# A change to a kernel

A Trainium2 kernel in Tile. Each change is traced through the code before it is run; then its result is given, and at the end why.

## The inputs

From the reference program:

~~~python
D_MODEL = 2048
BATCH = 1
SEQ = 256
DEPTH = 1
DEC_BATCH = 8
DEC_SEQ = 4
PAST_LEN = 2048
PAGE_SIZE = 128
D_CONV = D_MODEL // 2
CONV_A_WIDTH = 3
N_HEADS = 8
HEAD_DIM = 128
D_GDN = N_HEADS * HEAD_DIM
GDN_CONV_WIDTH = 4
CHUNK = 64
D_FF = 4 * D_MODEL
ALPHA = (2 * DEPTH) ** 0.25
BETA_INIT = (8 * DEPTH) ** -0.25
LN_EPS = 1e-5
NORM_EPS = 1e-6
SPLITS = (D_CONV, D_CONV, D_CONV, D_GDN, D_GDN, D_GDN, D_GDN, N_HEADS, N_HEADS, D_MODEL, D_MODEL)
D_PROJ = sum(SPLITS)
kernel_name = 'hybrid_shortconv_gdn_deepnorm_step'
_drawn_inputs = setup_inputs
def setup_inputs(seed: int = 0) -> dict:
    key = jax.random.key(seed)
    ks = jax.random.split(key, 24)
    f32 = jnp.float32
    nrm = lambda k, shape, s: jax.random.normal(k, shape, f32) * s
    col_scale = jnp.concatenate([
        jnp.ones((2 * D_CONV,), f32), jnp.full((D_CONV,), BETA_INIT, f32),
        jnp.ones((2 * D_GDN,), f32), jnp.full((D_GDN,), BETA_INIT, f32),
        jnp.ones((D_GDN + 2 * N_HEADS + 2 * D_MODEL,), f32)])
    dt = jnp.exp(jax.random.uniform(ks[5], (DEPTH, N_HEADS), f32, np.log(1e-3), np.log(1e-1)))
    return {
        'x_prompt': nrm(ks[0], (BATCH, SEQ, D_MODEL), 1.0),
        'x_sample': nrm(ks[1], (DEC_BATCH, DEC_SEQ, D_MODEL), 1.0),
        'state_conv_a': nrm(ks[2], (DEPTH, DEC_BATCH, CONV_A_WIDTH - 1, D_CONV), 1.0),
        'state_gdn_conv': nrm(ks[3], (DEPTH, DEC_BATCH, GDN_CONV_WIDTH - 1, 3 * D_GDN), 1.0),
        'state_gdn': nrm(ks[4], (DEPTH, DEC_BATCH, N_HEADS, HEAD_DIM, HEAD_DIM), 0.1),
        'w_in': nrm(ks[6], (DEPTH, D_MODEL, D_PROJ), D_MODEL ** -0.5) * col_scale,
        'conv_a_w': nrm(ks[7], (DEPTH, CONV_A_WIDTH, D_CONV), CONV_A_WIDTH ** -0.5),
        'gdn_conv_w': nrm(ks[8], (DEPTH, GDN_CONV_WIDTH, 3 * D_GDN), GDN_CONV_WIDTH ** -0.5),
        'a_log': jnp.log(jax.random.uniform(ks[9], (DEPTH, N_HEADS), f32, 1.0, 16.0)),
        'dt_bias': dt + jnp.log(-jnp.expm1(-dt)),
        'gdn_norm_w': 1.0 + nrm(ks[10], (DEPTH, HEAD_DIM), 0.02),
        'w_a_out': nrm(ks[11], (DEPTH, D_CONV, D_MODEL), BETA_INIT * D_CONV ** -0.5),
        'w_b_out': nrm(ks[12], (DEPTH, D_GDN, D_MODEL), BETA_INIT * D_GDN ** -0.5),
        'w_o': nrm(ks[13], (DEPTH, D_MODEL, D_MODEL), BETA_INIT * D_MODEL ** -0.5),
        'ln1_g': 1.0 + nrm(ks[14], (DEPTH, D_MODEL), 0.02),
        'ln1_b': nrm(ks[15], (DEPTH, D_MODEL), 0.02),
        'w_up': nrm(ks[16], (DEPTH, D_MODEL, D_FF), BETA_INIT * D_MODEL ** -0.5),
        'w_down': nrm(ks[17], (DEPTH, D_FF, D_MODEL), BETA_INIT * D_FF ** -0.5),
        'ln2_g': 1.0 + nrm(ks[18], (DEPTH, D_MODEL), 0.02),
        'ln2_b': nrm(ks[19], (DEPTH, D_MODEL), 0.02),
    }
def setup_inputs(seed=0):
    import zlib
    import numpy as np
    out = dict(_drawn_inputs(seed))
    spreads = {}
    factors = {'gdn_norm_w': 32.5, 'ln1_g': 7.372, 'ln1_b': 7.294, 'ln2_g': 8.091, 'ln2_b': 8.28}
    for name, (base, spread) in spreads.items():
        noise = np.random.default_rng([zlib.crc32(name.encode()), seed]).standard_normal(out[name].shape)
        drawn = base * np.exp(spread * noise) if base else spread * noise
        out[name] = __import__('jax').numpy.asarray(drawn.astype(out[name].dtype))
    for name, factor in factors.items():
        out[name] = (out[name] * factor).astype(out[name].dtype)
    return out
~~~

## The kernel

This version passes the check below. Parts that the changes do not touch are left out, as marked.

~~~python
from contextlib import ExitStack
import numpy as np
import concourse.bass as bass
import concourse.tile as tile
from concourse import mybir
from concourse._compat import with_exitstack
F32 = mybir.dt.float32
F32R = mybir.dt.float32r
I32 = mybir.dt.int32
AF = mybir.ActivationFunctionType
ALU = mybir.AluOpType
PSUM = bass.MemoryType.PSUM
P = 128
D = 2048
NP_ = 256
NS = 32
NT = NP_ + NS
NX = NT + 2
KT = D // P
H = 8
DFF = 8192
ALPHA = 2.0 ** 0.25
LN_EPS = 1e-5
NORM_EPS = 1e-6
INV_D = 1.0 / D
C_GB, C_GC, C_H, C_Q, C_K, C_V, C_Z, C_BA, C_MA, C_MB = (
    0, 1024, 2048, 3072, 4096, 5120, 6144, 7168, 7184, 9232)
GW = 256
KB = 4
AHEAD = 3
def _constants():
# ... lines 32 to 34 left out
    f["ident"] = k == m
    f["lcum"] = (k <= m) & (k // 64 == m // 64)
    f["lrem"] = (k > m) & (k // 64 == m // 64)
    f["ones"] = np.ones((P, P))
    f["hm"] = k // 64 == m // 64
# ... lines 40 to 48 left out
    inb = (ks >= 0) & (ks // 4 == mt // 4)
    f["lcums"] = inb & (ks <= mt)
    f["lrems"] = inb & (ks > mt)
    f["lsp"] = ks == mt
    same = k // 4 == m // 4
    f["l4"] = same & (k <= m)
    f["mbias4"] = np.where(same & (k <= m), 0.0, -1e30)
    f["mask1s"] = same & (k % 2 == 0) & (m == k + 1)
    f["sel"] = (k // 32) == (np.arange(8)[None, :] % 4)
    f["bm3"] = (ks >= 0) & (ks // 4 == np.arange(8)[None, :])
    f["bmask"] = (k % 32) // 4 == np.arange(8)[None, :]
    f["hmask"] = (k // 64) == np.arange(2)[None, :]
    offs, cols, o = {}, [], 0
    f["quart"] = (k % 32 == m % 32) * 0.25
    f["rowhi"] = np.isin(k, (0, 2, 3)) * 1.0
    f["rowlo"] = np.isin(k, (1, 4)) * 1.0
    early = ("lcum", "lrem", "lcums", "lrems", "lsp", "bm3", "hmask")
    late = ("quart", "rowhi", "rowlo")
    for n, a in [(n, a) for n, a in f.items() if n not in early + late] + [(n, f[n]) for n in early + late]:
        if n in (early[0], late[0]):
            offs["early" if n == early[0] else "late"] = o
        a = np.broadcast_to(np.asarray(a, np.float32), (P, a.shape[1]))
        offs[n] = (o, o + a.shape[1])
        o += a.shape[1]
        cols.append(a)
    fm = np.ascontiguousarray(np.concatenate(cols, 1), dtype=np.float32)
    g = {}
    j = k % 64
    for s in (8, 16, 32):
        g[s] = (j // (2 * s) == i // (2 * s)) & ((j // s) % 2 == 0) & ((i // s) % 2 == 1)
    g["s"] = same & ((k // 2) % 2 == 0) & ((m // 2) % 2 == 1)
    io, cols, o = {}, [], 0
    for n, a in g.items():
        io[n] = (o, o + a.shape[1])
        o += a.shape[1]
        cols.append(np.asarray(a, np.int32))
    im = np.ascontiguousarray(np.concatenate(cols, 1), dtype=np.int32)
    return fm, offs, im, io
CF, CF_AT, CI, CI_AT = _constants()
@with_exitstack
def hybrid_kernel(ctx: ExitStack, tc: tile.TileContext, A):
    nc = tc.nc
    ctx.enter_context(tc.manual_schedule())
    def pool(name, bufs=1, **kw):
        return ctx.enter_context(tc.tile_pool(name=name, bufs=bufs, **kw))
    cp = pool("cp")
    wp = pool("wp", 4)
    xp = pool("xp")
# ... lines 97 to 99 left out
    counter = [0]
    def nm(s):
        counter[0] += 1
        return f"{s}{counter[0]}"
    def gtile():
        n = nm("g")
        return gp.tile([P, 512], F32, tag="g", name=n)
    def bc(ap, n):
        sh = list(ap.shape)
        return ap.unsqueeze(len(sh)).to_broadcast(sh + [n])
    def bmid(ap, n):
        sh = list(ap.shape)
        return ap.unsqueeze(1).to_broadcast([sh[0], n] + sh[1:])
    act, dve, pe, gps, sp = nc.scalar, nc.vector, nc.tensor, nc.gpsimd, nc.sync
    def tt(out, a, b, op):
        dve.tensor_tensor(out=out, in0=a, in1=b, op=op)
    def stt(out, a, s, b, o0, o1):
        dve.scalar_tensor_tensor(out=out, in0=a, scalar=s, in1=b, op0=o0, op1=o1)
    MUL, ADD, SUB, MIN, MAX = ALU.mult, ALU.add, ALU.subtract, ALU.min, ALU.max
    w_in = A["w_in"][0]
    blocks = []
    def add_group(W, col0, row0, nk, acts, evac, width=NT):
        gi = dict(W=W, col0=col0, acts=acts, evac=evac, width=width)
        for j in range(nk // KB):
            blocks.append((gi, row0 + j * KB * P, j * KB, j == 0, j == nk // KB - 1))
    raw, his, los = {}, {}, {}
    due = {}
    fill = []
    def at(i, f):
        due.setdefault(i, []).append(f)
    def load(i):
        if i >= len(blocks):
            return
        gi, r0, k0, _, _ = blocks[i]
        t = wp.tile([P, KB, GW], F32, tag="raw", name=nm("raw"))
        sp.dma_start(t, gi["W"][r0:r0 + KB * P, gi["col0"]:gi["col0"] + GW]
                     .rearrange("(k p) c -> p k c", p=P))
        raw[i] = t
    def split_hi(i, step=KB):
        if i < len(blocks):
            his[i] = wp.tile([P, KB, GW], F32R, tag="hi", name=nm("hi"))
            for k in range(0, KB, step):
                act.copy(his[i][:, k:k + step], raw[i][:, k:k + step])
    def split_lo(i, step=KB):
        if i < len(blocks):
            los[i] = wp.tile([P, KB, GW], F32R, tag="lo", name=nm("lo"))
            r = raw.pop(i)
            for k in range(0, KB, step):
                tt(los[i][:, k:k + step], r[:, k:k + step], his[i][:, k:k + step], SUB)
    def matmuls(i):
        gi, r0, k0, first, last = blocks[i]
        if first:
            gi["ps"] = acp.tile([P, 2, 512], F32, tag="acc", name=nm("acc"))
# ... lines 153 to 156 left out
        for k in range(KB):
            for t in range(2):
# ... lines 159 to 163 left out
                en = last and k == KB - 1
                pe.matmul(o, wh, xh_, start=st, stop=False)
                pe.matmul(o, wh, xl_, start=False, stop=False)
                pe.matmul(o, wl, xh_, start=False, stop=en)
                if fill:
                    fill.pop(0)()
        if last:
            for n, f in enumerate(gi["evac"]):
                at(i + 1 + n, lambda f=f: f(ps))
    NE, NL = CF_AT["early"], CF_AT["late"]
    cf = cp.tile([P, NE], F32, name="cf")
    ci = cp.tile([P, CI.shape[1]], I32, name="ci")
    ao0 = ap_.tile([P, 2, H, NT], F32, tag="ao", name="ao0").rearrange("p a h t -> p (a h t)")
    cfe = ao0[:, 0:NL - NE]
    ph = {}
    def cst(n):
        a, b = CF_AT[n]
        if a >= NL:
            return ph["late"][:, a - NL:b - NL]
        return cf[:, a:b] if a < NE else cfe[:, a - NE:b - NE]
    def msk(n):
        a, b = CI_AT[n]
        return ci[:, a:b]
    ident = cst("ident")
    ones = cst("ones")
    xh = xp.tile([P, KT, NT], F32R, tag="XH", name="xh")
    xl = xp.tile([P, KT, NT], F32R, tag="XL", name="xl")
    hw = cp.tile([P, 24, 28], F32, name="hw")
    hwa = cp.tile([P, 8, 19], F32, name="hwa")
    lnp = cp.tile([P, 33], F32, name="lnp")
    wbar = ao0[:, 1024:1024 + 16 * KT].rearrange("p (k c) -> p k c", c=16)
    arow = cp.tile([P, 2, 8], F32, name="arow")
    epsc = cp.tile([P, 3], F32, name="epsc")
    stB = cp.tile([P, 24, 27], F32, name="stB")
    stA = cp.tile([P, 8, 18], F32, name="stA")
    gd = {}
    acts_x = lambda: (xh, xl)
    hooks = {}
    def conv_evac(sec, G, p):
        def piece(t):
            hh = 2 * p + t
            ti = sec * 8 + 4 * G + hh
            tl = {}
            def f(ps):
                gpool = gd["pool"]
                w1 = gpool.tile([P, 640], F32, tag="w1", name=nm("w1"), bufs=2)
                pad, cv = w1[:, 0:320], w1[:, 320:640]
                tl["cv"] = cv
                sm = pad[:, 259:315].rearrange("p (b s) -> p b s", s=7)
                gps.memset(pad[:, 0:3], 0.0)
                gps.tensor_copy(sm[:, :, 0:3], hw[:, ti, 0:24].rearrange("p (b j) -> p b j", j=3))
                act.copy(pad[:, 3:259], ps[:, t, 0:NP_])
                act.copy(sm[:, :, 3:7], ps[:, t, NP_:NT].rearrange("p (b s) -> p b s", s=4))
                c = cv[:, 0:312]
                dve.tensor_scalar(out=c, in0=pad[:, 0:312], scalar1=hw[:, ti, 24:25], scalar2=None, op0=MUL)
                for j in range(1, 4):
                    stt(c, pad[:, j:j + 312], hw[:, ti, 24 + j:25 + j], c, MUL, ADD)
                gps.tensor_copy(stB[:, ti, :].rearrange("p (g j) -> p g j", j=3),
                                pad[:, 256:319].rearrange("p (g s) -> p g s", s=7)[:, :, 0:3])
            def f2(ps):
                cv = tl["cv"]
                cs = cv[:, 259:315].rearrange("p (b s) -> p b s", s=7)[:, :, 0:4]
                if sec == 2:
                    act.activation(gd["v", G][:, hh // 2, :, hh % 2, :],
                                   cv[:, 0:NP_].rearrange("p (c x) -> p c x", c=4), AF.Silu)
                    act.activation(gd["vs", G][:, hh], cs, AF.Silu)
                else:
                    side_ = hh % 2 if sec == 1 else 1 - hh % 2
                    act.activation(gd["kq", G][:, hh, :, side_, :],
                                   cv[:, 0:NP_].rearrange("p (c x) -> p c x", c=4), AF.Silu)
                    act.activation(gd["kqs", G][:, 1 - sec, hh], cs, AF.Silu)
            return f, f2
        (a0, a1), (b0, b1) = piece(0), piece(1)
        def last(ps):
            a1(ps)
            b1(ps)
        return [a0, b0, last]
    mark = {}
    for G in range(2):
# ... lines 243 to 247 left out
    def h_evac(p):
        def f(ps):
            hs = gd["pool"].tile([P, 2, NT], F32, tag="hs", name=nm("hs"))
            act.copy(hs, ps[:, :, 0:NT])
            gd["hs"] = hs
        return [f]
    def gc_evac(p):
        def f(ps):
            pool_ = gd["pool"]
            pc, cc = (pool_.tile([P, 640], F32, tag="w1", name=nm("w1"), bufs=2).rearrange("p (t c) -> p t c", t=2)
                      for _ in range(2))
            gd["pc"], gd["cc"] = pc, cc
            hs = gd["hs"]
            gps.memset(pc[:, :, 0:2], 0.0)
            tt(pc[:, :, 2:258], ps[:, :, 0:NP_], hs[:, :, 0:NP_], MUL)
            for t in range(2):
                sm = pc[:, t, 258:306].rearrange("p (b s) -> p b s", s=6)
                gps.tensor_copy(sm[:, :, 0:2], hwa[:, 2 * p + t, 0:16].rearrange("p (b j) -> p b j", j=2))
                tt(sm[:, :, 2:6], ps[:, t, NP_:NT].rearrange("p (b s) -> p b s", s=4),
                   hs[:, t, NP_:NT].rearrange("p (b s) -> p b s", s=4), MUL)
        def f2(ps):
            pc, cc = gd["pc"], gd["cc"]
            for t in range(2):
                ti = 2 * p + t
                c = cc[:, t, 0:304]
                dve.tensor_scalar(out=c, in0=pc[:, t, 0:304], scalar1=hwa[:, ti, 16:17], scalar2=None, op0=MUL)
                for j in range(1, 3):
                    stt(c, pc[:, t, j:j + 304], hwa[:, ti, 16 + j:17 + j], c, MUL, ADD)
                gps.tensor_copy(stA[:, ti, :].rearrange("p (g j) -> p g j", j=2),
                                pc[:, t, 256:310].rearrange("p (g s) -> p g s", s=6)[:, :, 0:2])
        return [f, f2]
    def gb_evac(p):
        def f(ps):
            cc = gd["cc"]
            tt(gd["ao"][:, 0, 2 * p:2 * p + 2, 0:NP_], ps[:, :, 0:NP_], cc[:, :, 0:NP_], MUL)
            for t in range(2):
                tt(gd["ao"][:, 0, 2 * p + t, NP_:NT].rearrange("p (b s) -> p b s", s=4),
                   ps[:, t, NP_:NT].rearrange("p (b s) -> p b s", s=4),
                   cc[:, t, 258:306].rearrange("p (b s) -> p b s", s=6)[:, :, 0:4], MUL)
        return [f]
# ... lines 288 to 292 left out
    def z_evac(p):
        def f(ps):
            sz = gd["pool"].tile([P, 2, NT], F32, tag="hs", name=nm("sz"))
            act.activation(sz, ps[:, :, 0:NT], AF.Silu)
            o = gd["ao"][:, 1, 2 * p:2 * p + 2, :]
            stt(o, sz, lnp[:, 32:33], o, MUL, MUL)
        return [f]
# ... lines 300 to 303 left out
    def sig_evac(ps):
        sg = ph["pool"].tile([P, 2, NT], F32, tag="sg", name=nm("sg"), bufs=2)
        act.activation(sg, ps[:, :, 0:NT], AF.Sigmoid)
        ph["sg"] = sg
    def ya_evac(p):
        def f(ps):
            tt(ph["mg"][:, 2 * p:2 * p + 2, :], ps[:, :, 0:NT], ph["sg"], MUL)
        return [f]
    def yb_evac(p):
        def f(ps):
            if p == 0:
                ph["mh"] = ph["pool"].tile([P, KT, NT], F32R, tag="R1", name="mh")
                ph["ml"] = ph["pool"].tile([P, KT, NT], F32R, tag="R2", name="ml")
            s = slice(2 * p, 2 * p + 2)
            t = ph["pool"].tile([P, 2, NT], F32, tag="yt", name=nm("yt"), bufs=2)
            tt(t, ps[:, :, 0:NT], ph["sg"], MUL)
            tt(t, t, ph["mg"][:, s, :], ADD)
            act.copy(ph["mh"][:, s, :], t)
            tt(ph["ml"][:, s, :], t, ph["mh"][:, s, :], SUB)
        return [f]
# ... lines 324 to 329 left out
    def wo_evac(p):
        q = slice(2 * p, 2 * p + 2)
        def resid(ps):
            pl = ph["pool"]
            if p == 0:
                ph["dl"] = pl.tile([P, KT, NX], F32R, tag="R3", name="dl")
                ph["dh"] = pl.tile([P, KT, NX], F32R, tag="R4", name="dh")
                t = ap_.tile([P, 2, H, NT], F32, tag="ao", name="lns").rearrange("p a h t -> p (a h) t")
# ... lines 338 to 343 left out
            ph["s"] = pl.tile([P, 2, NT], F32, tag="yt", name=nm("s"), bufs=2)
# ... lines 345 to 349 left out
        def shift(ps):
            cps = gtile()
            dd = ph["s"]
            pe.matmul(cps[:, 0:NT], ones, dd[:, 0, :], start=True, stop=False)
            pe.matmul(cps[:, 0:NT], ones, dd[:, 1, :], start=False, stop=True)
            act.mul(ph["c"], cps[:, 0:NT], 1.0 / 256)
            tt(dd, dd, bmid(ph["c"], 2), SUB)
        def scaled(ps):
            dd, qa, da = ph["s"], ph["qa"], ph["da"]
            sd = ph["pool"].tile([P, 2, NT], F32, tag="sg", name=nm("sd"), bufs=2)
            for u in range(2):
                k = 2 * p + u
                dve.tensor_scalar(out=sd[:, u, :], in0=dd[:, u, :], scalar1=lnp[:, k:k + 1], scalar2=None, op0=MUL)
            act.copy(ph["dh"][:, q, 0:NT], sd)
            tt(ph["dl"][:, q, 0:NT], sd, ph["dh"][:, q, 0:NT], SUB)
        def sums(ps):
            dd, qa, da = ph["s"], ph["qa"], ph["da"]
            if p == 0:
                act.activation(qa, dd, AF.Square)
                act.copy(da, dd)
            else:
                s2 = ph["pool"].tile([P, 2, NT], F32, tag="sg", name=nm("sq"), bufs=2)
                act.activation(s2, dd, AF.Square)
                tt(da, da, dd, ADD)
                tt(qa, qa, s2, ADD)
        def both(*fs):
            def f(ps):
                for g in fs:
                    g(ps)
            return f
# ... lines 380 to 384 left out
    def norms(ps):
# ... lines 386 to 398 left out
        ph["acc"] = ph["pool"].tile([P, KT, NT], F32, tag="R1", name="acc")
    def residual1(p):
        tl = {}
        def f():
            _, _, av, nb = ph["ln"]
            q = slice(2 * p, 2 * p + 2)
            t = ph["pool"].tile([P, 2, NT], F32, tag="yt", name=nm("x1"), bufs=2)
            tt(t, ph["dh"][:, q, 0:NT], ph["dl"][:, q, 0:NT], ADD)
            tt(t, t, bmid(av, 2), MUL)
            for u in range(2):
                k = 2 * p + u
                stt(t[:, u, :], nb, lnp[:, k:k + 1], t[:, u, :], MUL, ADD)
            tl["t"] = t
        def f2():
            for u in range(2):
                k = 2 * p + u
                act.activation(ph["acc"][:, k, :], tl["t"][:, u, :], AF.Identity, bias=lnp[:, 16 + k:17 + k],
                               scale=ALPHA)
# ... lines 417 to 419 left out
    def up_evac(c, p):
        tl = {}
        def f(ps):
            pl = ph["pool"]
            _, _, av, nb = ph["ln"]
            if p == 0:
                ph["hh"] = xp.tile([P, KT, NT], F32R, tag="XH", name=nm("hh"))
                ph["hl"] = xp.tile([P, KT, NT], F32R, tag="XL", name=nm("hl"))
            s = slice(2 * p, 2 * p + 2)
            r = pl.tile([P, 2, NT], F32, tag="sg", name=nm("r"), bufs=2)
            q = pl.tile([P, 2, NT], F32, tag="yt", name=nm("r2"), bufs=2)
            w = pl.tile([P, 2, 2], F32, tag="w2", name=nm("w2"), bufs=2)
# ... lines 432 to 438 left out
        def f2(ps):
            s = slice(2 * p, 2 * p + 2)
            act.copy(ph["hh"][:, s, :], tl["q"])
            tt(ph["hl"][:, s, :], tl["q"], ph["hh"][:, s, :], SUB)
        return [f, f2]
    def down_evac(c, p):
        def f(ps):
            a = ph["acc"][:, 2 * p:2 * p + 2, :]
            tt(a, a, ps[:, :, 0:NT], ADD)
# ... lines 448 to 453 left out
            def rest(ps):
                for _ in hold:
                    for _ in _:
                        pass
                if p < 5:
                    tail_rows(p - 1)
            return [f, lambda ps: hold.extend(filter(None, [out_tiles(p, ps)])), rest]
        return [f]
    def tail_consts():
        g3 = ph["pool"].tile([P, KT, NT], F32, tag="R2", name="g3").rearrange("p k t -> p (k t)")
# ... lines 464 to 474 left out
    def tail_tiles():
        pl = ph["pool"]
        g4 = pl.tile([P, D + 256], F32R, tag="R4", name="g4")
        ph["m5"], ph["st5"] = g4[0:5, 0:D], g4[0:5, D:D + 256]
        r5 = pl.tile([P, KT * NX], F32, tag="R3", name="r5")
        ph["r5"] = r5[:, 0:2 * D].rearrange("p (a c) -> p a c", a=2)
        ph["Ys"], ph["cs"] = ph["r5"][:, 1, 0:512], ph["r5"][:, 1, 512:768]
        ph["bn"] = r5[:, 4096:4288].rearrange("p (b k s) -> p b k s", b=2, k=16)
        ph["bns"] = r5[:, 4288:4312].rearrange("p (k s) -> p k s", k=4)
        ph["sm"] = r5[:, 4320:4352]
        sp.dma_start(r5[0:3, 0:D], A["ln2_g"].to_broadcast([3, D]))
        sp.dma_start(r5[3:5, 0:D], A["ln2_b"].to_broadcast([2, D]))
    def tail_rows(n):
        c = slice(512 * n, 512 * n + 512)
        r5, m5 = ph["r5"], ph["m5"][:, c]
        raw_, lo = r5[0:5, 0, c], r5[0:5, 1, 1536:2048]
        act.copy(m5, raw_)
        tt(lo, raw_, m5, SUB)
        dve.tensor_scalar(out=m5, in0=m5, scalar1=cst("rowhi")[0:5, 0:1], scalar2=None, op0=MUL)
        stt(m5, lo, cst("rowlo")[0:5, 0:1], m5, MUL, ADD)
    def out_tiles(p, ps):
        if p == 0:
            ph["Y"] = ap_.tile([P, 2, D], F32, tag="ao", name="Y")
# ... lines 498 to 509 left out
        def scaled():
            for u in range(2):
                c = slice(256 * p + P * u, 256 * p + P * u + P)
                tt(Y[:, :, c], gv[u], bmid(ph["g2"][:, c], 2), MUL)
# ... lines 514 to 517 left out
        def sample():
            g2 = gtile()[:, 0:P]
            pe.transpose(g2, cs, ident)
            yield
            dve.bn_stats(out=ph["bns"][:, w, :], in_=g2)
            tt(Ys[:, w * P:(w + 1) * P], g2, ph["gs"][:, w * P:(w + 1) * P], MUL)
# ... lines 524 to 530 left out
    def final():
# ... lines 532 to 535 left out
        R = ph["pool"].tile([P, 2, 5], F32R, tag="mv", name="R")
# ... lines 537 to 555 left out
        def prepare(i):
            if i < 8:
                b, n = units[i]
                rank1[i] = gtile()
                pe.matmul(rank1[i], ph["st5"][:, b * P:(b + 1) * P], ph["m5"][:, 512 * n:512 * n + 512],
                          start=True, stop=True)
        prepare(1)
        rank1[0] = t0
        for i, (b, n) in enumerate(units):
# ... lines 565 to 572 left out
                if (b, n) == (0, 1):
                    pq = gtile()
                    pe.matmul(pq[:, 0:2], cst("quart"), mq, start=True, stop=True)
                    act.copy(me, pq[:, 0:2])
                if (b, n) == (0, 2):
                    stt(vs_, me[:, 0:1], me[:, 0:1], me[:, 1:2], MUL, SUB)
                    act.activation(ds, vs_, AF.Sqrt, bias=epsc[:, 0:1], scale=-1.0)
                if (b, n) == (0, 3):
                    dve.reciprocal(out=qs, in_=ds)
                    stt(ts, me[:, 0:1], -1.0, qs, MUL, MUL)
                    act.mul(ph["gs"], ph["gs"], ts)
                    gps.tensor_tensor(out=ph["gs"], in0=ph["gs"], in1=ph["bs"], op=ADD)
                if (b, n) == (1, 2):
                    stt(Ys, Ys, qs, ph["gs"], MUL, ADD)
# ... lines 587 to 597 left out
    tx_cm = tc.tile_pool(name="tx", bufs=1)
    tx = tx_cm.__enter__()
    warm = tx.tile([P, 512], mybir.dt.bfloat16, name="warm")
# ... lines 601 to 604 left out
    xr = [tx.tile([P, 3, 512], F32, name=f"xr{i}") for i in range(4)]
# ... lines 606 to 608 left out
    for i in range(4):
        c = slice(512 * i, 512 * i + 512)
        sp.dma_start(xr[i][:, 0:2, :], xpr[:, :, c])
        sp.dma_start(xr[i][0:NS, 2, :], xsr[:, c])
# ... lines 613 to 616 left out
    hwr = tx.tile([112, 768], F32, name="hwr")
    har = tx.tile([76, 256], F32, name="har")
    for g in range(4):
        c, c2 = slice(768 * g, 768 * g + 768), slice(256 * g, 256 * g + 256)
        gps.dma_start(hwr[28 * g:28 * g + 24, :], A["state_gdn_conv"][0].rearrange("b j c -> (b j) c")[:, c])
        gps.dma_start(hwr[28 * g + 24:28 * g + 28, :], A["gdn_conv_w"][0][:, c])
        gps.dma_start(har[19 * g:19 * g + 16, :], A["state_conv_a"][0].rearrange("b j c -> (b j) c")[:, c2])
        gps.dma_start(har[19 * g + 16:19 * g + 19, :], A["conv_a_w"][0][:, c2])
    lnr = tx.tile([33, P], F32, name="lnr")
    sp.dma_start(lnr[0:16, :], A["ln1_g"].rearrange("o (k p) -> (o k) p", p=P))
# ... lines 627 to 630 left out
    sp.dma_start(arow[:, 1, :], A["dt_bias"].to_broadcast([P, 8]))
    gps.memset(epsc[:, 0:1], LN_EPS)
    gps.memset(epsc[:, 1:2], NORM_EPS)
    gps.memset(epsc[:, 2:3], 1.28e-10)
    def x_tile(k):
        i, kk = k // 4, k % 4
        g = gtile()
        for b in range(2):
            pe.transpose(g[:, b * P:(b + 1) * P], xr[i][:, b, kk * P:(kk + 1) * P], ident)
        pe.transpose(g[:, NP_:NT], xr[i][0:NS, 2, kk * P:(kk + 1) * P], ident[0:NS, 0:NS])
        act.copy(xh[:, k, :], g[:, 0:NT])
        tt(xl[:, k, :], g[:, 0:NT], xh[:, k, :], SUB)
    def hist_tiles():
        g = gtile()
        for u in range(4):
            pe.transpose(g[:, u * 112:u * 112 + 112], hwr[:, u * P:(u + 1) * P], ident[0:112, 0:112])
        g2 = gtile()
        for u in range(2):
            pe.transpose(g2[:, u * 112:u * 112 + 112], hwr[:, (4 + u) * P:(5 + u) * P], ident[0:112, 0:112])
            pe.transpose(g2[:, 224 + u * 76:300 + u * 76], har[:, u * P:(u + 1) * P], ident[0:76, 0:76])
        pe.transpose(g2[:, 376:409], lnr, ident[0:33, 0:33])
        hv = hw.rearrange("p (g u) c -> p u g c", u=6)
        act.copy(hv[:, 0:4], g[:, 0:448].rearrange("p (u g c) -> p u g c", u=4, g=4))
        act.copy(hv[:, 4:6], g2[:, 0:224].rearrange("p (u g c) -> p u g c", u=2, g=4))
        act.copy(hwa.rearrange("p (g u) c -> p u g c", u=2),
                 g2[:, 224:376].rearrange("p (u g c) -> p u g c", u=2, g=4))
        act.copy(lnp, g2[:, 376:409])
    G_ = {}
    def gates():
        wba = gd["pool"].tile([P, KT, 32], F32R, tag="S0", name="wba")
        act.copy(wba[:, :, 0:16], wbar)
        tt(wba[:, :, 16:32], wbar, wba[:, :, 0:16], SUB)
        for _ in range(3):
            yield
        gb = gtile()
        for u, xx in enumerate((xh, xl)):
            for k in range(KT):
                pe.matmul(gb[0:32, 0:NT], wba[:, k, :], xx[:, k, :],
                          start=(k == 0 and u == 0), stop=(k == KT - 1 and u == 1))
            yield
        ba = gd["pool"].tile([P, 2, NT], F32, tag="hs", name="ba")[0:32, 0, :]
        act.copy(ba, gb[0:32, 0:NT])
        yield
        gt = gtile()
        for t, c in enumerate((0, 128, 160)):
            pe.transpose(gt[:, t * 32:t * 32 + 32], ba[:, c:c + P], ident[0:32, 0:32])
        bt = cp.tile([P, 3, 32], F32, name="bt")
        bs = cp.tile([P, 3, 16], F32, name="bs")
# ... lines 679 to 681 left out
        be = cp.tile([P, 3, 2, 8], F32, name="be")
        beta, g = be[:, :, 0, :], be[:, :, 1, :]
        act.activation(beta, bs[:, :, 0:8], AF.Sigmoid)
        u = cp.tile([P, 3, 8], F32, name="gu")
        e = cp.tile([P, 3, 8], F32, name="ge")
        w = cp.tile([P, 3, 8], F32, name="gw")
        ea = cp.tile([P, 8], F32, name="gea")
        tt(u, bs[:, :, 8:16], bmid(arow[:, 1, :], 3), ADD)
        stt(e, u, -1.0, u, MUL, MIN)
        act.activation(e, e, AF.Exp)
        act.activation(ea, arow[:, 0, :], AF.Exp)
        dve.tensor_scalar(out=w, in0=e, scalar1=1.0, scalar2=None, op0=ADD)
        stt(e, w, 1.0, e, SUB, SUB)
        act.activation(w, w, AF.Ln)
        tt(w, w, e, SUB)
        stt(w, u, 0.0, w, MAX, ADD)
        stt(g, w, -1.0, bmid(ea, 3), MUL, MUL)
        g2 = cp.tile([P, 2, 8, 2], F32, name="g2")
        tt(g2, bc(g[:, 0:2, :], 2), cst("hmask").unsqueeze(1).unsqueeze(1).to_broadcast([P, 2, 8, 2]), MUL)
        gm = cp.tile([P, 8, 8], F32, name="gm")
        tt(gm, bmid(g[:, 2, :], 8), bc(cst("bm3"), 8), MUL)
        yield
        yield
        q = gtile()
        gp_ = g[:, 0:2, :]
        pe.matmul(q[:, 0:16], cst("lcum"), gp_, start=True, stop=True)
        pe.matmul(q[:, 16:32], cst("lrem"), gp_, start=True, stop=True)
        pe.matmul(q[:, 32:64], ones, g2.rearrange("p a b c -> p (a b c)"), start=True, stop=True)
        pe.matmul(q[:, 64:128], ones, gm.rearrange("p a b -> p (a b)"), start=True, stop=True)
        pe.matmul(q[:, 128:136], cst("lcums"), g[:, 2, :], start=True, stop=True)
        pe.matmul(q[:, 136:144], cst("lrems"), g[:, 2, :], start=True, stop=True)
        pe.matmul(q[:, 144:160], cst("lsp"), be[:, 2, :, :], start=True, stop=True)
        ge = cp.tile([P, 96], F32, name="gexp")
        qt = cp.tile([P, 6, 2, 8], F32, name="qt")
# ... lines 716 to 720 left out
        gpt = cp.tile([P, 6, 4, 4], F32, name="gpt")
        gsw = cp.tile([P, 4, 4], F32, name="gsw")
# ... lines 723 to 725 left out
        for half in range(2):
            src = slice(64 * half, 64 * half + 64)
            for par in range(2):
                gps.tensor_copy(gv[64 * par:64 * par + 64, half], qv[src, par])
                gps.tensor_copy(gw[64 - 64 * par:128 - 64 * par, half], qv[src, par, 0])
        s4 = cp.tile([P, 4, 8], F32, name="s4")
        s1 = cp.tile([P, 4, 2], F32, name="s1")
        tt(s4, q[:, 128:160].rearrange("p (q h) -> p q h", h=8), bmid(cst("sel"), 4), MUL)
        dve.tensor_reduce(out=s1.rearrange("p a b -> p (a b)"), in_=s4.rearrange("p q (g h) -> p (q g) h", h=4),
                          axis=mybir.AxisListType.X, op=ADD)
        sx = cp.tile([P, 4, 2], F32, name="sx")
        act.activation(sx[:, 0:2, :], s1[:, 0:2, :], AF.Exp)
        dve.tensor_scalar(out=sx[:, 2, :], in0=sx[:, 0, :], scalar1=-1.0, scalar2=None, op0=MUL)
        dve.tensor_scalar(out=sx[:, 3, :], in0=s1[:, 0, :], scalar1=-1.0, scalar2=None, op0=MUL)
        G_.update(eg=gpt[:, 0], kd=gpt[:, 1], ngc=gpt[:, 2], neg=gpt[:, 3], beta=gpt[:, 4], g=gpt[:, 5], egs=gsw,
                  egl=ge[:, 0:32].rearrange("p (b h c) -> p b h c", b=2, c=2),
                  egls=ge[:, 32:96].rearrange("p (b h) -> p b h", b=8),
                  s_g=s1[:, 3, :], s_beta=s1[:, 2, :], s_eg=sx[:, 0, :], s_kd=sx[:, 1, :],
                  s_neg=sx[:, 2, :], s_ngc=sx[:, 3, :])
        yield
    def gdn(G):
        pl = gd["pool"]
        hs = slice(4 * G, 4 * G + 4)
        pr = slice(2 * G, 2 * G + 2)
        kq, kqs, vf, vfs = gd["kq", G], gd["kqs", G], gd["v", G], gd["vs", G]
        S0 = pl.tile([P, 4, 8, P], F32, tag="S0", name=nm("S0"))
        for hh in range(4):
            gps.dma_start(S0[:, hh], A["state_gdn"][0, :, 4 * G + hh].rearrange("b d e -> d b e"))
        def T(shape, tag):
            return pl.tile(shape, F32, tag=tag, name=nm(tag))
        def qc(ap):
            return ap.rearrange("p c r -> p (c r)")
# ... lines 758 to 766 left out
        gl = T([P, 4, 2, 64], "gl")
# ... lines 768 to 793 left out
        kds = T([P, P], "kds")
# ... lines 795 to 814 left out
        tt(sc[:, 0:1], G_["s_kd"][:, G:G + 1], srk, MUL)
        tt(sc[:, 1:2], G_["s_beta"][:, G:G + 1], srk, MUL)
        stt(sc[:, 2:3], sc[:, 1:2], -1.0, srk, MUL, MUL)
        E = T([P, 4, 2, 64], "E")
        tt(E, gr.rearrange("p (c r x) -> p c r x", c=4, r=2), bc(G_["ngc"][:, :, pr], 64), ADD)
        Ef = E.rearrange("p c r x -> p (c r) x")
        tt(Ef, Ef, bmid(cst("mbias"), 8), ADD)
        yield
        act.activation(Ef, Ef, AF.Exp)
        act.mul(kds, kds, sc[:, 0:1])
        kdf = kdec.rearrange("p c r x -> p (c r) x")
        tt(kdf, kdf, bc(qc(kdr), P), MUL)
        yield
        kkp, kqp = gtile(), gtile()
        for c in range(4):
            for hh in range(4):
# ... lines 831 to 834 left out
                pe.matmul(kqp[rows[par], q:q + 64], ks_, kq[:, hh, c, 1 - par, :], start=True, stop=True)
        nM = T([P, 8, 64], "gl")
        xt = T([P, 2, 8, 64], "xt")
        X, Tm = xt[:, 0], xt[:, 1]
        U = T([P, 8, 64], "U")
        tt(nM, Ef, bc(qc(nbr), 64), MUL)
        tt(nM, kkp.rearrange("p (q c) -> p q c", c=64), nM, MUL)
        tt(Ef, Ef, bc(rn[:, 0:8], 64), MUL)
        for par in range(2):
            tt(aT[rows[par], :, 64 - 64 * par:128 - 64 * par],
# ... lines 845 to 850 left out
        t8 = sqr[:, 128:192].rearrange("p (q j) -> p q j", q=8)
        i8 = cst("i8")
        tt(Tm, nM, bmid(cst("mask8"), 8), MUL)
        dve.tensor_reduce(out=n8, in_=Tm.rearrange("p q (b j) -> p q j b", b=8), axis=mybir.AxisListType.X, op=ADD)
        tt(n8, n8, bmid(cst("i8u"), 8), MUL)
        tt(n8, n8, bmid(i8, 8), ADD)
        tt(X.rearrange("p q (k j) -> p q k j", k=8), n8.unsqueeze(2).to_broadcast([P, 8, 8, 8]),
           i8.unsqueeze(1).unsqueeze(3).to_broadcast([P, 8, 8, 8]), MUL)
        kso = T([P, 2, P], "kso")
        pk = gtile()
        def states_of(hh):
            for u in range(2):
                gps.tensor_copy(kqm[:, 32 * u:32 * u + 544].rearrange("p (b x) -> p b x", x=68)[:, :, 0:4],
                                kqs[:, u, hh])
            o = pk[64 * (hh % 2):64 * (hh % 2) + 64, (hh // 2) * P:(hh // 2) * P + P]
            for b in range(8):
                pe.matmul(o, kqm[:, 64 * b:64 * b + 64], S0[:, hh, b, :], start=(b == 0), stop=(b == 7))
            for u in range(2):
                act.copy(kso[32 * hh:32 * hh + 32, u, :], o[32 * u:32 * u + 32, :])
        def pairs(out, a, b):
            for q in range(8):
                for par in range(2):
                    r = rows[par]
                    pe.matmul(out[r, q * 64:q * 64 + 64], a[r, q, :], b[r, q, :], start=True, stop=True)
# ... lines 875 to 877 left out
        n88 = gtile()
        pe.matmul(n88, cst("bo8"), X.rearrange("p q c -> p (q c)"), start=True, stop=True)
        nb = n88.rearrange("p (q k j) -> p q k j", q=8, k=8)
        dve.tensor_copy(u8, bmid(i8, 8))
        for j in range(1, 8):
            tt(t8[:, :, 0:j + 1], u8[:, :, 0:j + 1], nb[:, :, 0:j + 1, j], MUL)
            dve.tensor_reduce(out=u8[:, :, j], in_=t8[:, :, 0:j + 1], axis=mybir.AxisListType.X, op=ADD)
        tt(U.rearrange("p q (b j) -> p q b j", b=8), u8.unsqueeze(2).to_broadcast([P, 8, 8, 8]),
           cst("mask8").rearrange("p (b j) -> p b j", b=8).unsqueeze(1).to_broadcast([P, 8, 8, 8]), MUL)
        dve.transpose(out=Tf, in_=Uf)
        for _ in range(3):
            yield
        for s in (8, 16, 32):
            px = gtile()
            pairs(px, nM, Tm)
            act.copy(X, px.rearrange("p (q c) -> p q c", c=64))
            yield
            pq = gtile()
            pairs(pq, X, U)
            dve.copy_predicated(U, bmid(msk(s), 8), pq.rearrange("p (q c) -> p q c", c=64))
            if s < 32:
                dve.transpose(out=Tf, in_=Uf)
            states_of({8: 1, 16: 2, 32: 3}[s])
            yield
        for par in range(2):
            act.copy(U128[rows[par], :, 64 * par:64 * par + 64], U[rows[par]])
        osm = T([P, P], "osm")
        done = []
        def sample():
            sp1 = gtile()
            pe.matmul(sp1[:, 0:128], kst, kst, start=True, stop=True)
            pe.matmul(sp1[:, 128:256], kst, qst, start=True, stop=True)
            pe.matmul(sp1[:, 256:384], G_["s_g"][:, G:G + 1].to_broadcast([P, P]), cst("l4"), start=True, stop=True)
            pe.transpose(sp1[:, 384:512], vfs.rearrange("p h b t -> p (h b t)"), ident)
            nMs = T([P, P], "nMs")
            aTs = T([P, P], "aTs")
            Us = T([P, P], "Us")
            stt(Es, sp1[:, 256:384], G_["s_ngc"][:, G:G + 1], cst("mbias4"), ADD, ADD)
            act.activation(Es, Es, AF.Exp)
            vs = T([P, P], "vs")
            act.mul(vs, sp1[:, 384:512], snk)
            stt(nMs, sp1[:, 0:128], sc[:, 2:3], Es, MUL, MUL)
            stt(aTs, sp1[:, 128:256], srk, Es, MUL, MUL)
            tt(Us, nMs, cst("mask1s"), MUL)
            tt(Us, Us, ident, ADD)
            dve.transpose(out=Ts, in_=Us)
            yield
            yield
            pxs = gtile()
            pe.matmul(pxs[:, 0:P], nMs, Ts, start=True, stop=True)
            act.copy(Xs, pxs[:, 0:P])
            stt(vs, kso[:, 0, :], G_["s_neg"][:, G:G + 1], vs, MUL, ADD)
            act.mul(osm, kso[:, 1, :], G_["s_eg"][:, G:G + 1])
            yield
            pqs = gtile()
            pe.matmul(pqs[:, 0:P], Xs, Us, start=True, stop=True)
            dve.copy_predicated(Us, msk("s"), pqs[:, 0:P])
            yield
            pv_ = gtile()
            pe.matmul(pv_[:, 0:P], Us, vs, start=True, stop=True)
            vns = T([P, P], "vns")
            act.mul(vns, pv_[:, 0:P], sc[:, 1:2])
            yield
            po = gtile()
            pe.matmul(po[:, 0:P], aTs, vns, start=True, stop=True)
            tt(osm, osm, po[:, 0:P], ADD)
            done.append(1)
            kdx = pl.tile([P, 2, P], F32R, tag="kdx", name=nm("kdx"))
            vnx = pl.tile([P, 2, P], F32R, tag="kso", name=nm("vnx"))
            for w, src in ((kdx, kds), (vnx, vns)):
                act.copy(w[:, 0, :], src)
                tt(w[:, 1, :], src, w[:, 0, :], SUB)
            vm = []
            for u, tag in enumerate(("vmh", "vml")):
                vm.append(pl.tile([P, 8, P], F32R, tag=tag, name=nm(tag)))
                yield
                gps.tensor_tensor(out=vm[u], in0=bmid(vnx[:, u, :], 8), in1=bc(cst("bmask"), P), op=MUL)
            yield
            for hh in range(4):
                for j in range(2):
                    pn = gtile()
                    r = slice(32 * hh, 32 * hh + 32)
                    w = slice(4 * j, 4 * j + 4)
                    pe.matmul(pn, kdx[r, 0, :], vm[0][r, w, :], start=True, stop=False)
                    pe.matmul(pn, kdx[r, 0, :], vm[1][r, w, :], start=False, stop=False)
                    pe.matmul(pn, kdx[r, 1, :], vm[0][r, w, :], start=False, stop=True)
                    for b in range(4):
                        bb = 4 * j + b
                        stt(S0[:, hh, bb, :], S0[:, hh, bb, :], G_["egls"][:, bb, 4 * G + hh:4 * G + hh + 1],
                            pn[:, b * P:(b + 1) * P], MUL, ADD)
                    yield
                gps.dma_start(A["new_gdn_sample"][0, :, 4 * G + hh].rearrange("b d e -> d b e"), S0[:, hh])
        while cur[0] < mark["kqv_end", G] + 3:
            yield
        aux.append(sample())
        v = T([P, 4, 2, P], "v")
        for u in range(2):
            vt = gtile()
            for w in range(4):
                pe.transpose(vt[:, w * P:(w + 1) * P], vf[:, w % 2, 2 * u + w // 2].rearrange("p a x -> p (a x)"), ident)
            tt(v[:, 2 * u:2 * u + 2].rearrange("p c r x -> p (c r) x"), vt.rearrange("p (q x) -> p q x", q=4),
               bc(nr[:, 4 * u:4 * u + 4], P), MUL)
        yield
        S = T([P, 4, P], "E")
        o = T([P, 4, 2, P], "xt")
        for c in range(4):
            blk, half = c // 2, c % 2
            if c:
# ... lines 986 to 989 left out
                for hh in range(4):
                    r = rows[hh % 2]
                    stt(v[r, c, hh // 2, :], p1[r, hh, :], G_["neg"][r, c, 2 * G + hh // 2:2 * G + hh // 2 + 1],
                        v[r, c, hh // 2, :], MUL, ADD)
                for par in range(2):
                    r = rows[1 - par]
                    tt(o[r, c], p1[r, par::2, :], bc(G_["egs"][r, c, pr], P), MUL)
                yield
            p2 = gtile()
            for p in range(2):
                pe.matmul(p2[:, p * P:(p + 1) * P], U128[:, 2 * c + p, :], v[:, c, p, :], start=True, stop=True)
            tt(v[:, c], p2[:, 0:256].rearrange("p (r x) -> p r x", r=2), bc(brk[:, c, :], P), MUL)
            yield
            p3, p4 = [gtile()[:, 0:256].rearrange("p (h c) -> p h c", h=2) for _ in range(2)], gtile()
# ... lines 1004 to 1014 left out
            else:
                for hh in range(4):
                    stt(S[:, hh, :], S[:, hh, :], G_["egl"][:, blk, 4 * G + hh, half:half + 1],
                        p3[hh % 2][:, hh // 2, :], MUL, ADD)
                tt(o[:, c], o[:, c], p4v, ADD)
            yield
        gps.dma_start(A["new_gdn_prompt"][0, 0, hs].rearrange("h d e -> d h e"), S)
        while not done:
            yield
        so = T([P, 9], "so")
        of = o.rearrange("p c r x -> p (c r) x")
# ... lines 1026 to 1032 left out
        stt(so, so, 1.0 / P, sq9, MUL, ADD)
        act.activation(so, so, AF.Sqrt, bias=epsc[:, 2:3])
        dve.reciprocal(out=so, in_=so)
        tt(of, of, bc(so[:, 0:8], P), MUL)
        act.mul(osm, osm, so[:, 8:9])
        yield
        yield
        for u in range(2):
            pt = gtile()
            for w in range(4):
                pe.transpose(pt[:, w * P:(w + 1) * P], of[:, 4 * u + w, :], ident)
            pv = pt.rearrange("p (c r s x) -> p s c r x", c=2, r=2, s=2)
            for par in range(2):
                act.copy(gd["ao"][:, 1, 4 * G + par:4 * G + 4:2, P * u:P * u + P].rearrange("p r (c x) -> p c r x", c=2),
                         pv[:, 1 - par])
        pt = gtile()
        pe.transpose(pt[:, 0:P], osm, ident)
        act.copy(gd["ao"][:, 1, hs, NP_:NT], pt[:, 0:P].rearrange("p (h t) -> p h t", h=4))
        yield
    def states():
        while cur[0] < mark["z"]:
            yield
        tags = ["gl", "vmh", "vml"]
        for src, n, npr, ntl, prompt, sample in (
                (stB, 27, 3, 24, A["new_gdn_conv_prompt"][0, 0], A["new_gdn_conv_sample"][0]),
                (stA, 18, 2, 8, A["new_conv_a_prompt"][0, 0], A["new_conv_a_sample"][0])):
            for q0 in range(0, ntl // 4, 4):
                nq = min(4, ntl // 4 - q0)
                pt = gtile()
                st = gd["pool"].tile([P, 512], F32, tag=tags.pop(), name=nm("st"))
                for q in range(nq):
                    t = 4 * (q0 + q)
                    pe.transpose(pt[0:4 * n, q * P:(q + 1) * P], src[:, t:t + 4, :].rearrange("p t r -> p (t r)"),
                                 ident)
                act.copy(st[0:4 * n, 0:nq * P], pt[0:4 * n, 0:nq * P])
                for u in range(4):
                    so = st[n * u:n * u + n, 0:nq * P].rearrange("r (q c) -> r q c", c=P)
                    for dst, r in ((prompt, slice(0, npr)), (sample.rearrange("b j c -> (b j) c"), slice(npr, n))):
                        d = dst.rearrange("r (q u c) -> r q u c", u=4, c=P)
                        gps.dma_start(d[:, q0:q0 + nq, u, :], so[r])
                yield
    def side():
        yield from gates()
        for G in range(2):
            while cur[0] < mark["kqv", G] + 20 or aux:
                yield
            yield from gdn(G)
        aux.append(states())
    cur = [0]
    aux = []
    his[0] = wp.tile([P, KB, GW], F32R, tag="hi", name=nm("hi"))
    los[0] = wp.tile([P, KB, GW], F32R, tag="lo", name=nm("lo"))
    t = raw.pop(0)
    for k in range(KB + 2):
        if k < KB:
            x_tile(k)
        if k > 1:
            act.copy(his[0][:, k - 2], t[:, k - 2])
            tt(los[0][:, k - 2], t[:, k - 2], his[0][:, k - 2], SUB)
    load(4)
    for i in range(3):
# ... lines 1094 to 1104 left out
    for p in range(8):
        for n, f in enumerate(residual1(p)):
            at(mark["up"] + 6 + 4 * p + n, f)
    for i in range(3, len(blocks)):
        cur[0] = i
        split_hi(i + AHEAD)
        if i == 4:
            hist_tiles()
            tx_cm.__exit__(None, None, None)
            gcm = tc.tile_pool(name="gdn", bufs=1)
            gpool = gcm.__enter__()
            gd["pool"] = gpool
            for G in range(2):
                gd["kq", G] = gpool.tile([P, 4, 4, 2, 64], F32, tag="kq", name=f"kq{G}", bufs=2)
                gd["kqs", G] = gpool.tile([P, 2, 4, 8, 4], F32, tag="kqs", name=f"kqs{G}", bufs=2)
                gd["v", G] = gpool.tile([P, 2, 4, 2, 64], F32, tag="vf", name=f"vf{G}")
                gd["vs", G] = gpool.tile([P, 4, 8, 4], F32, tag="vfs", name=f"vfs{G}")
        if i > 3 and sgen:
# ... lines 1123 to 1130 left out
            if i == mark["conv"] + 1:
                gd["ao"] = ap_.tile([P, 2, H, NT], F32, tag="ao", name="ao")
# ... lines 1133 to 1135 left out
        if i == mark["merge"]:
# ... lines 1137 to 1139 left out
            r1 = p3.tile([P, KT, NT], F32R, tag="R1", name="ahl")
            r4 = p3.tile([P, KT, NX], F32R, tag="R4", name="ohl")
            ph["mg"] = p3.tile([P, KT, NX], F32, tag="R3", name="mg")[:, :, 0:NT]
            def halves(key, r, src):
                for q in range(2):
                    s = slice(4 * q, 4 * q + 4)
                    s8 = slice(8 + 4 * q, 12 + 4 * q)
                    act.copy(r[:, s, 0:NT], src[:, s, :])
                    tt(r[:, s8, 0:NT], src[:, s, :], r[:, s, 0:NT], SUB)
                ph[key + "h"], ph[key + "l"] = r[:, 0:8, :], r[:, 8:16, :]
# ... lines 1150 to 1161 left out
_INS = ['x_prompt', 'x_sample', 'state_conv_a', 'state_gdn_conv', 'state_gdn', 'w_in', 'conv_a_w', 'gdn_conv_w',
        'a_log', 'dt_bias', 'gdn_norm_w', 'w_a_out', 'w_b_out', 'w_o', 'ln1_g', 'ln1_b', 'w_up', 'w_down',
        'ln2_g', 'ln2_b']
_OUTS = [('y_prompt', (1, 256, 2048)), ('y_sample', (8, 4, 2048)), ('new_conv_a_prompt', (1, 1, 2, 1024)),
# ... lines 1166 to 1168 left out
def kernel(**inputs):
# ... lines 1170 to 1175 left out
    for name, a in given.items():
        arrays[f"in_{name}_dram"] = a
        aps[name] = nc.dram_tensor(f"in_{name}_dram", a.shape, mybir.dt.from_np(a.dtype), kind="ExternalInput").ap()
    for i, (name, shape) in enumerate(_OUTS):
        aps[name] = nc.dram_tensor(f"out_{i}_dram", shape, F32, kind="ExternalOutput").ap()
# ... lines 1181 to 1185 left out
~~~

## The check

Each version is built for the chip and then run in the instruction-level simulator with its race detector on. The run must end, and the outputs must be finite and agree with the reference within bounds. A version can fail by a data race, a semaphore race, a deadlock, NaN or inf, wrong values, a read of memory that it has not written, or a refusal by the build. The simulator fills memory that was never written with NaN and refuses most reads of bytes that still belong to an earlier tile. Tile gives a tile its slot at its first write; tiles of one tag take their slots in the order in which the code first writes them, while other ready work may be reordered; a deadlock over slots is found when the kernel is built.

## Change 1, to the kernel above

~~~diff
--- before.py
+++ after.py
@@ -62,7 +62,8 @@
     f["quart"] = (k % 32 == m % 32) * 0.25
     f["rowhi"] = np.isin(k, (0, 2, 3)) * 1.0
     f["rowlo"] = np.isin(k, (1, 4)) * 1.0
-    early = ("lcum", "lrem", "lcums", "lrems", "lsp", "bm3", "hmask")
+    f["same32"] = k % 32 == m % 32
+    early = ("same32", "lcum", "lrem", "lcums", "lrems", "lsp", "bm3", "hmask")
     late = ("quart", "rowhi", "rowlo")
     for n, a in [(n, a) for n, a in f.items() if n not in early + late] + [(n, f[n]) for n in early + late]:
         if n in (early[0], late[0]):
@@ -194,6 +195,7 @@
     wbar = ao0[:, 1024:1024 + 16 * KT].rearrange("p (k c) -> p k c", c=16)
     arow = cp.tile([P, 2, 8], F32, name="arow")
     epsc = cp.tile([P, 3], F32, name="epsc")
+    same32 = cp.tile([P, P], F32R, name="same32")
     stB = cp.tile([P, 24, 27], F32, name="stB")
     stA = cp.tile([P, 8, 18], F32, name="stA")
     gd = {}
@@ -658,6 +660,7 @@
     G_ = {}
     def gates():
         wba = gd["pool"].tile([P, KT, 32], F32R, tag="S0", name="wba")
+        act.copy(same32, cst("same32"))
         act.copy(wba[:, :, 0:16], wbar)
         tt(wba[:, :, 16:32], wbar, wba[:, :, 0:16], SUB)
         for _ in range(3):
@@ -903,6 +906,8 @@
             act.copy(U128[rows[par], :, 64 * par:64 * par + 64], U[rows[par]])
         osm = T([P, P], "osm")
         done = []
+        def decay(hh):
+            gps.tensor_tensor(out=S0[:, hh], in0=S0[:, hh], in1=bc(G_["egls"][:, :, 4 * G + hh], P), op=MUL)
         def sample():
             sp1 = gtile()
             pe.matmul(sp1[:, 0:128], kst, kst, start=True, stop=True)
@@ -923,12 +928,16 @@
             dve.transpose(out=Ts, in_=Us)
             yield
             yield
+            for hh in range(2):
+                decay(hh)
             pxs = gtile()
             pe.matmul(pxs[:, 0:P], nMs, Ts, start=True, stop=True)
             act.copy(Xs, pxs[:, 0:P])
             stt(vs, kso[:, 0, :], G_["s_neg"][:, G:G + 1], vs, MUL, ADD)
             act.mul(osm, kso[:, 1, :], G_["s_eg"][:, G:G + 1])
             yield
+            for hh in range(2, 4):
+                decay(hh)
             pqs = gtile()
             pe.matmul(pqs[:, 0:P], Xs, Us, start=True, stop=True)
             dve.copy_predicated(Us, msk("s"), pqs[:, 0:P])
@@ -942,31 +951,49 @@
             pe.matmul(po[:, 0:P], aTs, vns, start=True, stop=True)
             tt(osm, osm, po[:, 0:P], ADD)
             done.append(1)
-            kdx = pl.tile([P, 2, P], F32R, tag="kdx", name=nm("kdx"))
-            vnx = pl.tile([P, 2, P], F32R, tag="kso", name=nm("vnx"))
-            for w, src in ((kdx, kds), (vnx, vns)):
-                act.copy(w[:, 0, :], src)
-                tt(w[:, 1, :], src, w[:, 0, :], SUB)
-            vm = []
-            for u, tag in enumerate(("vmh", "vml")):
-                vm.append(pl.tile([P, 8, P], F32R, tag=tag, name=nm(tag)))
-                yield
-                gps.tensor_tensor(out=vm[u], in0=bmid(vnx[:, u, :], 8), in1=bc(cst("bmask"), P), op=MUL)
-            yield
+            xs = pl.tile([P, 2, 2, P], F32R, tag="gl", name=nm("xs"))
+            for w, src in enumerate((kds, vns)):
+                act.copy(xs[:, 0, w, :], src)
+                tt(xs[:, 1, w, :], src, xs[:, 0, w, :], SUB)
+            yield
+            yield
+            kv3 = pl.tile([P, 2, 2, P], F32R, tag="U", name=nm("kv3"))
+            def repeat(hh):
+                if hh < 4:
+                    r = slice(32 * hh, 32 * hh + 32)
+                    pb = gtile()[:, 0:256].rearrange("p (w d) -> p w d", w=2)
+                    for part in range(2):
+                        pe.matmul(pb, same32[r, :], xs[r, part], start=(part == 0), stop=(part == 1))
+                    kv = kv3[:, hh % 2]
+                    act.copy(kv, pb)
+                    for w, a_, b_ in ((0, 64, 128), (1, 32, 64), (1, 96, 128)):
+                        tt(kv[a_:b_, w, :], pb[a_:b_, w, :], kv[a_:b_, w, :], SUB)
+            vm = {}
+            def spread(hh):
+                if hh < 4:
+                    vm[hh] = pl.tile([P, 8, P], F32R, tag=("vmh", "vml")[hh % 2], name=nm("vm"))
+                    gps.tensor_tensor(out=vm[hh], in0=bmid(kv3[:, hh % 2, 1, :], 8), in1=bc(cst("bmask"), P),
+                                      op=MUL)
+            repeat(0)
+            yield
+            repeat(1)
+            spread(0)
+            yield
+            def store(hh):
+                gps.dma_start(A["new_gdn_sample"][0, :, 4 * G + hh].rearrange("b d e -> d b e"), S0[:, hh])
             for hh in range(4):
+                spread(hh + 1)
+                if hh:
+                    store(hh - 1)
                 for j in range(2):
                     pn = gtile()
-                    r = slice(32 * hh, 32 * hh + 32)
-                    w = slice(4 * j, 4 * j + 4)
-                    pe.matmul(pn, kdx[r, 0, :], vm[0][r, w, :], start=True, stop=False)
-                    pe.matmul(pn, kdx[r, 0, :], vm[1][r, w, :], start=False, stop=False)
-                    pe.matmul(pn, kdx[r, 1, :], vm[0][r, w, :], start=False, stop=True)
-                    for b in range(4):
-                        bb = 4 * j + b
-                        stt(S0[:, hh, bb, :], S0[:, hh, bb, :], G_["egls"][:, bb, 4 * G + hh:4 * G + hh + 1],
-                            pn[:, b * P:(b + 1) * P], MUL, ADD)
+                    pe.matmul(pn, kv3[:, hh % 2, 0, :], vm[hh][:, 4 * j:4 * j + 4, :], start=True, stop=True)
+                    sv = S0[:, hh, 4 * j:4 * j + 4, :]
+                    tt(sv, sv, pn.rearrange("p (b e) -> p b e", b=4), ADD)
+                    if j:
+                        repeat(hh + 2)
                     yield
-                gps.dma_start(A["new_gdn_sample"][0, :, 4 * G + hh].rearrange("b d e -> d b e"), S0[:, hh])
+            store(3)
         while cur[0] < mark["kqv_end", G] + 3:
             yield
         aux.append(sample())
@@ -1045,6 +1072,7 @@
             for par in range(2):
                 act.copy(gd["ao"][:, 1, 4 * G + par:4 * G + 4:2, P * u:P * u + P].rearrange("p r (c x) -> p c r x", c=2),
                          pv[:, 1 - par])
+        yield
         pt = gtile()
         pe.transpose(pt[:, 0:P], osm, ident)
         act.copy(gd["ao"][:, 1, hs, NP_:NT], pt[:, 0:P].rearrange("p (h t) -> p h t", h=4))
~~~

### Trace

1. The hunks, in order.
- a. `_constants`: new `f["same32"]`, [128,128], first in `early`; `cfe = ao0[:, 0:NL - NE]` grows by 128 columns.
- b. New tile `same32`, [P,P] F32R in `cp`.
- c. `gates`: `act.copy(same32, cst("same32"))`.
- d. `decay(hh)`: GpSimd multiplies `S0[:, hh]` in place by `egls`; called for 0,1 before `pxs`, for 2,3 before `pqs`.
- e. `kdx`, `vnx` (tags kdx, kso) go; `xs` (tag gl), `kv3` (tag U), `repeat`, `spread` (tags vmh, vml), `store` come; one matmul and one `tt` per (hh, j).
- f. One more `yield` before the last transpose in `gdn`.

2. Hunk a. Does `cfe` reach `wbar` at column 1024 of `ao0`? Widths: `lcum` 128, `lrem` 128, `bm3` 8, `hmask` 2. `lcums`, `lrems` and `lsp` depend on `ks`, `mt`, defined in left-out lines; their matmul outputs `q[:, 128:160]` feed `s4` on all partitions, so 128 each. Old total 650, new 778, below 1024. `offs["early"]` is set at `early[0]`, now `same32`, so `cst("same32")` is `cfe[:, 0:128]`. The DMA that fills `cfe` is left out. No overlap.

3. Hunks b, c. The copy is ScalarE, F32 to F32R, values 0 and 1, the form of `act.copy(wba[:, :, 0:16], wbar)`. It sits in `gates`, where `cst("lcum")` is still read from `ao0`, before `gd["ao"]` retakes the tag. `same32` is first read in `repeat`, after `yield from gates()`. Growth is 512 bytes per partition. Tag kdx (1024 bytes) goes; `xs` and `kv3` are 2·2·128·4 = 2048 bytes, equal to `gl` [4,2,64] and `U` [8,64]. Space does not rise.

4. Hunk d. `G_["egls"][:, :, 4*G+hh]` is [P,8], broadcast to [P,8,128], the shape of `S0[:, hh]`. `ge` lives in `cp`, so GpSimd touches SBUF only. Is the undecayed `S0` still needed? Its readers are the matmuls of `states_of`; 1, 2, 3 run in the `s` loop before `sample` is even created, and `states_of(0)` is not printed but must precede the read of `kso` in `sample`. Tile adds the write-after-read wait. Nothing later reads the old state. The later `tt(sv, sv, pn, ADD)` completes S0·egls + update, as the removed `stt` did.

5. Slot of `xs`, tag gl, pool `gdn` with `bufs=1`. The holder is `nM`, last read by `pairs(px, nM, Tm)` at s = 32, before `sample` starts. The next holders are `gl` of `gdn(1)` and the third `st` of `states`. `side` waits `while ... or aux` before `gdn(1)`, so `sample` is fully traced. But `tags.pop()` gives vml, vmh, then gl, and `states` first waits for `mark["z"]`. The `aux` driver is left out. The old loop held vmh and vml for 11 yields after `done`, the new one for 12, with one yield added in `gdn`, so the relative position is kept.

6. Slot of `kv3`, tag U. `U` is last read by `act.copy(U128[...], U[rows[par]])`; the chunk loop reads `U128`, a separate name. The tags of `U128`, `Xs`, `Ts` are left out. On the printed lines the slot is free.

7. `repeat(hh)`. `same32[r, :]` is [32,128] at partitions 32·hh, `xs[r, part]` is [32,2,128] at the same partitions: K = 32, M = 128, N = 256, both F32R. Output row m receives row 32·hh + m%32; hi with `start`, lo accumulated, so `pb` holds kds and vns replicated four times. Both matmuls use one row tile and each `repeat` has its own `gtile`, so no two row tiles share a live bank. `act.copy(kv, pb)` writes hi on all 128 partitions and both w, so `kv3[:, 0]` and `kv3[:, 1]` are fully written by `repeat(0)`, `repeat(1)` before any read.

8. The three `tt`. Ranges 64:128, 32:64, 96:128 start on quadrant boundaries; each has one PSUM input and one SBUF input, in place, same partitions. They read `kv` after the ScalarE copy, which orders the two engines on the bank. Result by quadrant: k = hi, hi, lo, lo; v = hi, lo, hi, lo. The contraction over 128 partitions gives kh·vh + kh·vl + kl·vh + kl·vl, the old three terms plus the fourth. `bmask` is `(k % 32) // 4 == b`, equal in every quadrant, so batch selection is unchanged.

9. The loop by hand. Before it: `repeat(0)` slot 0, `repeat(1)` slot 1, `spread(0)` into vmh.
- hh=0: `spread(1)` reads slot 1, writes vml; two matmuls read slot 0 and vm0; `repeat(2)` overwrites slot 0 after both.
- hh=1: `spread(2)` reads slot 0, takes vmh, whose readers were issued at hh=0; `store(0)`; matmuls on slot 1, vm1; `repeat(3)` overwrites slot 1.
- hh=2: `spread(3)` takes vml after the hh=1 matmuls; `store(1)`; matmuls on slot 0, vm2; `repeat(4)` is empty.
- hh=3: `spread(4)` empty; `store(2)`; slot 1, vm3; then `store(3)`.
Each head meets its own k and v, each store follows both adds of its head. `pn` is 4·128 = 512 columns, one bank, `start=True`.

10. Can a slot wait close a cycle? `spread(2)` on GpSimd waits for hh=0 matmuls and `repeat(2)`, all traced earlier; `store` waits for earlier VectorE adds. Every `pb` and `pn` is written and consumed with no yield between, so no `g` slot is held across foreign work. `spread` reads F32R `kv3` in SBUF and an SBUF constant and writes F32R. The removed `stt` waits are replaced by dependencies on `S0` through `decay` and `tt`; `decay(0)`, `decay(1)` touch disjoint slices. All waits point backwards.

11. Hunk f holds no PSUM tile open: both `pt` of the `u` loop are copied out first, and `osm` is final.

12. Weighing. No fault follows from the printed lines. The riskiest new access is the overwrite of `kv3[:, hh % 2]` by `repeat(hh + 2)`, closed by `if j:` placing it after the second matmul of head hh and after `spread(hh)`. What remains possible is a slot clash of `states` with vmh, vml in the unseen driver, matched by the added yield, or a builder objection to the partial-partition F32R writes. The version should pass.

Verdict before the run: it passes the check (chance of passing: 77 in 100).

### Result

The version passed the check.

## Why change 1 passed

A near version failed with a data race:

~~~text
PsumBankConflict: PSUM bank conflict (core 0): PE WRITE(g274_2488) and the earlier PE WRITE(g274_2488) both use PSUM bank 6, partitions 0-31, and nothing orders them: the earlier instruction is PE instruction #1443 and engine PE is only synchronized with PE instructions through #1415. PSUM collision: two Tensor Engine matmuls from different row tiles (stationary operands at SBUF partitions 0 and 32, tiling mode 32x128) write the same PSUM bank quadrant (partitions 0-127 and 0-127) without ordering. The PE array runs different row tiles of one tiling mode concurrently; on trn2 this is NRT error 1004 (PSUM_COLLISION) at 4 or more fp32 columns per matmul and silently wrong sums at 1-2 columns.
[cut]
~~~

From that version to this one (the hunks that bear on the fault; 4 others are left out):

~~~diff
--- before.py
+++ after.py
@@ -952,40 +958,41 @@
             yield
             yield
-            banks = []
-            for pair in range(2):
-                pb = gtile()
-                for u in range(2):
-                    r = slice(32 * (2 * pair + u), 32 * (2 * pair + u) + 32)
+            kv3 = pl.tile([P, 2, 2, P], F32R, tag="U", name=nm("kv3"))
+            def repeat(hh):
+                if hh < 4:
+                    r = slice(32 * hh, 32 * hh + 32)
+                    pb = gtile()[:, 0:256].rearrange("p (w d) -> p w d", w=2)
                     for part in range(2):
-                        pe.matmul(pb[:, 256 * u:256 * u + 256], same32[r, :],
-                                  xs[r, part].rearrange("p w d -> p (w d)"), start=(part == 0), stop=(part == 1))
-                banks.append(pb.rearrange("p (u w d) -> p u w d", u=2, w=2))
-            kv3 = []
-            for pair in range(2):
-                kv = pl.tile([P, 2, 2, P], F32R, tag=("U", "gl")[pair], name=nm("kv3"))
-                kv3.append(kv)
-                act.copy(kv, banks[pair])
-                for w, a_, b_ in ((0, 64, 128), (1, 32, 64), (1, 96, 128)):
-                    tt(kv[a_:b_, :, w, :], banks[pair][a_:b_, :, w, :], kv[a_:b_, :, w, :], SUB)
-                yield
+                        pe.matmul(pb, same32[r, :], xs[r, part], start=(part == 0), stop=(part == 1))
+                    kv = kv3[:, hh % 2]
+                    act.copy(kv, pb)
+                    for w, a_, b_ in ((0, 64, 128), (1, 32, 64), (1, 96, 128)):
+                        tt(kv[a_:b_, w, :], pb[a_:b_, w, :], kv[a_:b_, w, :], SUB)
             vm = {}
             def spread(hh):
                 if hh < 4:
                     vm[hh] = pl.tile([P, 8, P], F32R, tag=("vmh", "vml")[hh % 2], name=nm("vm"))
-                    gps.tensor_tensor(out=vm[hh], in0=bmid(kv3[hh // 2][:, hh % 2, 1, :], 8), in1=bc(cst("bmask"), P),
+                    gps.tensor_tensor(out=vm[hh], in0=bmid(kv3[:, hh % 2, 1, :], 8), in1=bc(cst("bmask"), P),
                                       op=MUL)
+            repeat(0)
+            yield
+            repeat(1)
             spread(0)
             yield
+            def store(hh):
+                gps.dma_start(A["new_gdn_sample"][0, :, 4 * G + hh].rearrange("b d e -> d b e"), S0[:, hh])
             for hh in range(4):
                 spread(hh + 1)
+                if hh:
+                    store(hh - 1)
                 for j in range(2):
                     pn = gtile()
-                    pe.matmul(pn, kv3[hh // 2][:, hh % 2, 0, :], vm[hh][:, 4 * j:4 * j + 4, :], start=True, stop=True)
-                    for b in range(4):
-                        bb = 4 * j + b
-                        stt(S0[:, hh, bb, :], S0[:, hh, bb, :], G_["egls"][:, bb, 4 * G + hh:4 * G + hh + 1],
-                            pn[:, b * P:(b + 1) * P], MUL, ADD)
+                    pe.matmul(pn, kv3[:, hh % 2, 0, :], vm[hh][:, 4 * j:4 * j + 4, :], start=True, stop=True)
+                    sv = S0[:, hh, 4 * j:4 * j + 4, :]
+                    tt(sv, sv, pn.rearrange("p (b e) -> p b e", b=4), ADD)
+                    if j:
+                        repeat(hh + 2)
                     yield
-                gps.dma_start(A["new_gdn_sample"][0, :, 4 * G + hh].rearrange("b d e -> d b e"), S0[:, hh])
+            store(3)
         while cur[0] < mark["kqv_end", G] + 3:
             yield
~~~

The exposed place was the replication matmul in `repeat`. Its operands `same32[r, :]` and `xs[r, part]` start at partition 32·hh with K = 32, so each head is a different row tile, and each writes all 128 PSUM partitions. The deciding rule is in the Trainium skill, "PSUM — Partial Sum Buffer": two TensorE writes from different row tiles must not reach one bank at the same time, and software has to keep them apart. The message states the same rule and agrees with the page.

The near version took one `pb = gtile()` per pair and wrote `pb[:, 256 * u:256 * u + 256]` for u = 0 and 1. Its message names two PE writes to `g274_2488`, bank 6, with stationary operands at partitions 0 and 32, which is likely heads 0 and 1 of pair 0. Disjoint columns do not help.

This version has `pb = gtile()[:, 0:256]` inside `repeat`: one [P, 512] fp32 tile, a whole 2 KiB bank, per head. Its two matmuls share one `r`, and a later tile in that slot waits for the `act.copy` and `tt` readers. The original kernel was protected the same way: each `pn = gtile()` was written from a single `r`. Not run on a chip.

The trace in hindsight. Step 7 decided it: "each `repeat` has its own `gtile`", the line the near version lacked; step 12 ranked the `kv3` overwrite above it.

Step 5 miscounts: "for 11 yields after `done`, the new one for 12". Before the last matmul reading the `vm` tiles the old code passes 2+1+7 = 10 yields, the new 2+1+1+7 = 11; the difference of one stands. "six yields after `done`" for `repeat(3)` is seven: 2+1+1+2+1.

Step 3's "Space does not rise" sets a tile of pool `cp` against a tag of pool `gdn`. `cp` is opened at the start for the whole kernel, while `gdn` is opened only at `i == 4`, after `tx` is closed. Outside `gdn`, for one while `tx` is open, `same32` adds 512 bytes per partition; the pass shows that they fit.

Steps 2, 4, 5 and 6 rested on left-out lines: the widths of `lcums`, `lrems`, `lsp`, the place of `states_of(0)`, the `aux` driver, the tag of `U128`. The pass settles, for the build and simulator, the slot clash with `states` and the partial-partition F32R writes.

To carry over. When a change adds matmuls with K = 32 whose operands start at different partitions, list which of them write each PSUM tile, and check that no PSUM bank quadrant is written from different row tiles of one tiling mode without ordering; separate column ranges of a bank do not keep them apart.
